# A change to a kernel

A Trainium2 kernel in Tile. Each change is traced through the code before it is run; then its result is given, and at the end why.

## The inputs

From the reference program:

~~~python
D_MODEL = 1024
BATCH = 1
SEQ = 256
DEPTH = 2
N_MIXERS = 2
N_HEADS = 16
HEAD_DIM = D_MODEL // N_HEADS
MOBA_BLOCK = 256
MOBA_TOPK = 3
Q_CHUNK = 32
ROPE_THETA = 10000.0
CONV_WIDTH = 3
D_FF = 2816
RMS_EPS = 1e-6
NEG_INF = -1e30
N_CONV_LAYERS = (DEPTH + 1) // 2
N_ATTN_LAYERS = DEPTH // 2
kernel_name = "hybrid_shortconv_moba_convffn"
_drawn_inputs = setup_inputs
def setup_inputs(seed: int = 0) -> dict:
    key = jax.random.key(seed)
    ks = jax.random.split(key, 16)
    D = D_MODEL
    f32 = jnp.float32
    def nrm(k, shape, scale):
        return jax.random.normal(k, shape, dtype=f32) * scale
    return {
        "x": nrm(ks[0], (BATCH, SEQ, D), 1.0),
        "mix_norm": 1.0 + nrm(ks[1], (DEPTH, D), 0.02),
        "sc_w_in": nrm(ks[2], (N_CONV_LAYERS, D, 3 * D), D ** -0.5),
        "sc_w_conv": nrm(ks[3], (N_CONV_LAYERS, CONV_WIDTH, D), CONV_WIDTH ** -0.5),
        "sc_w_out": nrm(ks[4], (N_CONV_LAYERS, D, D), D ** -0.5),
        "moba_w_qkv": nrm(ks[5], (N_ATTN_LAYERS, D, 3 * D), D ** -0.5),
        "moba_w_o": nrm(ks[6], (N_ATTN_LAYERS, D, D), D ** -0.5),
        "ffn_norm": 1.0 + nrm(ks[7], (DEPTH, D), 0.02),
        "ffn_w_up": nrm(ks[8], (DEPTH, D, 2 * D_FF), D ** -0.5),
        "ffn_w_conv": nrm(ks[9], (DEPTH, CONV_WIDTH, 2 * D_FF), CONV_WIDTH ** -0.5),
        "ffn_w_down": nrm(ks[10], (DEPTH, D_FF, D), D_FF ** -0.5),
        "final_norm": 1.0 + nrm(ks[11], (D,), 0.02),
    }
def setup_inputs(seed=0):
    import zlib
    import numpy as np
    out = dict(_drawn_inputs(seed))
    spreads = {}
    factors = {'ffn_norm': 3.469, 'final_norm': 2.827}
    for name, (base, spread) in spreads.items():
        noise = np.random.default_rng([zlib.crc32(name.encode()), seed]).standard_normal(out[name].shape)
        drawn = base * np.exp(spread * noise) if base else spread * noise
        out[name] = __import__('jax').numpy.asarray(drawn.astype(out[name].dtype))
    for name, factor in factors.items():
        out[name] = (out[name] * factor).astype(out[name].dtype)
    return out
~~~

## The kernel

This version passes the check below.

~~~python
from contextlib import ExitStack
import numpy as np
import concourse.bass as bass
import concourse.tile as tile
from concourse import mybir
from concourse._compat import with_exitstack
F32 = mybir.dt.float32
F32R = mybir.dt.float32r
AF = mybir.ActivationFunctionType
ALU = mybir.AluOpType
P = 128
D = 1024
T = 256
DFF = 2816
NH = 16
HD = 64
ND = D // P
NF = DFF // P
EPS = 1e-6
NEG = -1e30
U = 1024
LAG_MIX = 3
LAG_FFN = 4
NG = 4
GROUPS = 4
LOADS = 4
SPLITS = 5
NBIG = 14
NT = 10
LINE = 128
INPUTS_AT = {0: 0, "out": 0, 1: 0, "down0": 0, 2: 0, "o": 0, 3: 0, "down1": 0}
NPS = 7
WARM = 8
FIRST = [(0, ((0, 0),)), (0, ((0, 1), (0, 2)))]
FIRST += [(k, tuple((j, i) for i in range(3))) for k, j in ((0, 1), (1, 0), (1, 1))]
FIRST += [(k, tuple((j, i) for j in range(2) for i in range(3))) for k in range(2, ND)]
def weight_plan():
    plan = [("first", n) for n in range(len(FIRST))]
    for j in range(ND):
        if j > 1:
            plan += [("in", 0, 1, j), ("in", 0, 2, j), ("in", 0, 0, j)]
        if j >= LAG_MIX:
            plan.append(("out", 0, j - LAG_MIX))
    plan += [("out", 0, j) for j in range(ND - LAG_MIX, ND)]
    for layer in range(2):
        if layer == 1:
            for g in range(GROUPS):
                plan += [(n, g, half) for n in "qk" for half in range(2)]
                if g in (0, GROUPS - 1):
                    plan += [("v", g // 2, c) for c in range(4)]
            plan += [("o", m) for m in range(ND)]
        for j in range(NF):
            plan += [("up", layer, 0, j), ("up", layer, 1, j)]
            if j >= LAG_FFN:
                plan.append(("down", layer, j - LAG_FFN))
        plan += [("down", layer, j) for j in range(NF - LAG_FFN, NF)]
    return plan
PLAN = weight_plan()
INDEX = {k: i for i, k in enumerate(PLAN)}
NU = len(PLAN)
def weights_at(u, part):
    n = PLAN[u]
    if n[0] == "v" or n[:2] == ("down", 1):
        return 64
    if n[0] == "up" and n[1] == 1 and n[3] > LAG_FFN:
        return 16 if part == "lo" else 48
    second = {"first": n[1] % 2, "in": n[2:3] == (2,), "out": True, "down": False, "up": n[2:3] == (1,)}
    return 16 if second.get(n[0], n[-1] % 2) else 48
WIDTH = [P * len(FIRST[k[1]][1]) if k[0] == "first" else U for k in PLAN]
CHUNKS = [[0, 1, 2, 3, 4], [5, 6], [7, 8], [9, 10]]
while CHUNKS[-1][-1] + 1 < NU:
    _s = CHUNKS[-1][-1] + 1
    CHUNKS.append(list(range(_s, min(_s + 2, NU))))
CHUNK_OF = {u: (c, sum(WIDTH[v] for v in us if v < u)) for c, us in enumerate(CHUNKS) for u in us}
CHUNK_WIDTH = [sum(WIDTH[u] for u in us) for us in CHUNKS]
CHUNK_START = [P * sum(CHUNK_WIDTH[:c]) for c in range(len(CHUNKS))]
class InOrder:
    def __init__(self, tc, engine):
        self.tc, self.engine, self.last = tc, engine, None
    def __getattr__(self, name):
        f = getattr(self.engine, name)
        def call(*args, **kw):
            r = f(*args, **kw)
            if self.last is not None:
                self.tc.add_manual_dep(
                    r.ins,
                    self.last.name,
                    mybir.DependencyInfo(
                        mybir.DependencyClass.NoSync, mybir.DependencyReason.DATA
                    ),
                    reason="issue order",
                )
            self.last = r.ins
            return r
        return call
@with_exitstack
def trunk(ctx: ExitStack, tc: tile.TileContext, x, wall, small, ropes, masks, final, out):
    nc = tc.nc
    V, S, G, E, Q = (
        InOrder(tc, e) for e in (nc.vector, nc.scalar, nc.gpsimd, nc.tensor, nc.sync)
    )
    cp = ctx.enter_context(tc.tile_pool(name="cp", bufs=1))
    wp = ctx.enter_context(tc.tile_pool(name="wp", bufs=LOADS))
    ap_ = ctx.enter_context(tc.tile_pool(name="act", bufs=2))
    pp = ctx.enter_context(tc.tile_pool(name="pp", bufs=4, space=bass.MemoryType.PSUM))
    head = cp.tile([P, NG * ND + 2 * T], F32, name="head")
    gn_c = head[:, : NG * ND]
    xt = [head[:, NG * ND :].rearrange("p (a t) -> p a t", a=2)]
    xt += [cp.tile([P, 2, T], F32, name=f"xt{i}") for i in range(1, 4)]
    sm = cp.tile([P, 3 * ND + 2 * 3 * 2 * NF], F32, name="sm")
    rope = cp.tile([P, 3, T], F32, name="rope")
    mk = cp.tile([P, P + T], F32, name="mk")
    ones = cp.tile([P, P], F32, name="ones")
    eps = cp.tile([P, 80], F32, name="eps")[:, 0:1]
    ones_r = cp.tile([P, P + 80], F32R, name="ones_r")[:, :P]
    def line(pool, w, off=0, dtype=F32, **kw):
        return pool.tile([P, -(-(off + w) // LINE) * LINE], dtype, **kw)[:, off : off + w]
    def gain(i, m):
        return gn_c[:, i * ND + m : i * ND + m + 1]
    def mix_tap(t, j):
        o = t * ND + j
        return sm[:, o : o + 1]
    def ffn_tap(layer, t, half, j):
        o = 3 * ND + ((layer * 3 + t) * 2 + half) * NF + j
        return sm[:, o : o + 1]
    state = {"dma": 0, "split": 0}
    raw, hi, lo = {}, {}, {}
    def load_chunk():
        c = state["dma"]
        state["dma"] += 1
        w = CHUNK_WIDTH[c]
        raw[c] = wp.tile([P, w], F32, name=f"raw{c}", tag="raw", bufs=LOADS)
        s = CHUNK_START[c]
        src = wall[s : s + P * w].rearrange("(p f) -> p f", p=P)
        cuts = [CHUNK_OF[u][1] for u in CHUNKS[c]] + [w] if c < 4 else [0, w]
        for a, b in zip(cuts, cuts[1:]):
            Q.dma_start(raw[c][:, a:b], src[:, a:b])
    def load_x(queue, a, b):
        o = NG * ND + 2 * T
        if b <= o:
            queue.dma_start(head[:, a:b], x[:, a:b])
        else:
            dst = xt[1 + (a - o) // (2 * T)]
            queue.dma_start(dst, x[:, a:b].rearrange("p (a t) -> p a t", a=2))
    def split_next():
        u = state["split"]
        if u >= NU:
            return
        state["split"] += 1
        c, o = CHUNK_OF[u]
        while state["dma"] <= min(c + LOADS - 1, len(CHUNKS) - 1):
            load_chunk()
        w = WIDTH[u]
        src = raw[c][:, o : o + w]
        at = {n: weights_at(u, n) for n in ("hi", "lo")}
        hi[u], lo[u] = (
            line(wp, U + 127 - at[n], at[n], F32R, name=f"{n}{u}", tag=n, bufs=SPLITS)[:, :w]
            for n in ("hi", "lo")
        )
        if u < 2:
            V.tensor_copy(hi[u], src)
            if u == 0:
                scaled(0, (0,), nm0)
                split_next()
                for v, part in ((0, src), (1, raw[0][:, P : 3 * P])):
                    V.tensor_sub(lo[v], part, hi[v].bitcast(F32))
            return
        S.activation(hi[u], src, AF.Copy)
        V.tensor_sub(lo[u], src, hi[u].bitcast(F32))
    def unit(key):
        u = INDEX[key]
        while state["split"] <= u:
            split_next()
        return hi[u], lo[u]
    tasks = []
    def spawn(*gens):
        tasks.extend(gens)
    def slot(splits=1):
        for _ in range(splits):
            split_next()
        for g in sorted(tasks, key=lambda g: g.__name__ == "rotate"):
            if next(g, StopIteration) is StopIteration:
                tasks.remove(g)
    def bank(name, tag="b"):
        return pp.tile([P, 2, T], F32, name=name, tag=tag, bufs=4)
    class Norm:
        def __init__(self):
            self.xh, self.xl, self.sq, self.total = [None] * ND, [None] * ND, [], None
    def xslice(m):
        return xt[m // 2][:, m % 2, :]
    def square(i, pair, nm):
        nm.sq.append(pair_tile(f"sq{i}_{pair}"))
        S.activation(nm.sq[-1], xt[pair], AF.Square)
    def sum_squares(i, nm, early=False):
        if early:
            a = nm.sq[0]
            for pair in range(1, 4):
                V.tensor_add(a, a, nm.sq[pair])
                yield
        else:
            a, b, c, d = nm.sq
            V.tensor_add(a, a, b)
            V.tensor_add(c, c, d)
            yield
            V.tensor_add(a, a, c)
        total = half_tile(f"total{i}")
        V.tensor_add(total, a[:, 0, :], a[:, 1, :])
        nm.total = [
            ap_.tile([P, T], F32R, name=f"total{c}{i}", tag=f"total{c}", bufs=1) for c in "hl"
        ]
        V.tensor_copy(nm.total[0], total)
        V.tensor_sub(nm.total[1], total, nm.total[0].bitcast(F32))
    def scaled(i, ms, nm):
        for m in ms:
            xh, xl = (
                line(ap_, T, INPUTS_AT[i], F32R, name=f"x{c}{i}_{m}", tag=f"x{c}{m}", bufs=1)
                for c in "hl"
            )
            S.activation(xh, xslice(m), AF.Copy, scale=gain(i, m))
            V.scalar_tensor_tensor(
                xl, xslice(m), gain(i, m), xh.bitcast(F32), op0=ALU.mult, op1=ALU.subtract
            )
            nm.xh[m], nm.xl[m] = xh, xl
    def prep(i, pair, nm, splits=2):
        scaled(i, (2 * pair, 2 * pair + 1), nm)
        if pair:
            square(i, pair - 1, nm)
        if pair == 3:
            square(i, pair, nm)
            sums = sum_squares(i, nm)
            next(sums)
            for _ in range(splits):
                split_next()
            next(sums, None)
    def table(func):
        t = line(ap_, 1, name="table", tag="table", bufs=1)
        S.activation(t, ones[:, 0:1], func)
    def finish_norm(i, nm, squared=False, cols=False, tag="b"):
        ps = bank(f"ss{i}", tag=tag)
        for part, total in enumerate(nm.total):
            kw = {"start": False, "stop": part == 1, "skip_group_check": True}
            E.matmul(ps[:, 0, :], ones_r, total, **{**kw, "start": part == 0})
            for t in range(2 if cols else 0):
                E.matmul(
                    ps[:, 1, 2 * t : 2 * t + 2], total[:, t * P : (t + 1) * P], ones_r[:, 0:2], **kw
                )
        n = T + 4 if cols else T
        rms = line(ap_, T + 4, name=f"rms{i}", tag="rms", bufs=1)
        ss = ps.rearrange("p a t -> p (a t)")[:, :n]
        S.activation(rms[:, :n], ss, AF.Sqrt, bias=eps, scale=1.0 / D)
        nm.r = line(ap_, T + 4, name=f"rstd{i}", tag="rstd", bufs=2)
        V.reciprocal(nm.r[:, :n], rms[:, :n])
        if squared:
            nm.r2 = ap_.tile([P, T], F32, name=f"rstd2{i}", tag="rstd2", bufs=1)
            V.tensor_mul(nm.r2, nm.r[:, :T], nm.r[:, :T])
    def passes(dst, w, a, start, stop):
        wh, wl = w
        ah, al = a
        kw = {"skip_group_check": True}
        E.matmul(dst, wh, ah, start=start, stop=False, **kw)
        E.matmul(dst, wh, al, start=False, stop=False, **kw)
        E.matmul(dst, wl, ah, start=False, stop=stop, **kw)
    def project(dst, w, nm, ks=range(ND), start=True):
        wh, wl = w
        for k in ks:
            s = slice(k * P, (k + 1) * P)
            passes(
                dst, (wh[:, s], wl[:, s]), (nm.xh[k], nm.xl[k]), start=start and k == 0, stop=k == ND - 1
            )
    class Accum:
        def __init__(self, name):
            self.b = [bank(f"{name}{i}", tag="a") for i in range(4)]
        def add(self, key, a, first, last, ms=range(ND)):
            wh, wl = unit(key)
            for m in ms:
                s = slice(m * P, (m + 1) * P)
                passes(
                    self.b[m // 2][:, m % 2, :],
                    (wh[:, s], wl[:, s]),
                    a,
                    start=first and m % 2 == 0,
                    stop=last,
                )
        def finish(self, keys, parts, then):
            for pair in range(4):
                for m in (2 * pair, 2 * pair + 1):
                    for n, (key, a) in enumerate(zip(keys, parts)):
                        self.add(key, a, False, n == len(keys) - 1, [m])
                V.tensor_add(xt[pair], xt[pair], self.b[pair])
                if pair:
                    then(pair - 1)
            then(3)
    class TokenAccum:
        def __init__(self, name):
            self.b = [
                [bank(f"{name}{t}{h}", tag="a").rearrange("p a t -> p (a t)") for h in range(2)]
                for t in range(2)
            ]
        def seed(self):
            for t in range(2):
                for m in range(ND):
                    E.matmul(
                        self.b[t][m // 4][:, m % 4 * P : (m % 4 + 1) * P],
                        xslice(m)[:, t * P : (t + 1) * P],
                        ident,
                        is_transpose=True,
                        start=m % 4 == 0,
                        stop=False,
                        skip_group_check=True,
                    )
        def add(self, key, a, first, last, ts=range(2), cols=((0, 512), (512, D))):
            if first:
                self.seed()
            wh, wl = unit(key)
            kw = {"skip_group_check": True}
            for t in ts:
                ah, al = (v[:, t * P : (t + 1) * P] for v in a)
                for c0, c1 in cols:
                    s = slice(c0, c1)
                    dst = self.b[t][c0 // 512][:, c0 % 512 : c0 % 512 + c1 - c0]
                    E.matmul(dst, ah, wh[:, s], start=False, stop=False, **kw)
                    E.matmul(dst, al, wh[:, s], start=False, stop=False, **kw)
                    E.matmul(dst, ah, wl[:, s], start=False, stop=last, **kw)
        def finish(self, keys, parts, then):
            for t in range(2):
                norm = self.norm(t)
                next(norm)
                for cols in ((0, 512), (512, D)):
                    for n, (key, a) in enumerate(zip(keys, parts)):
                        self.add(key, a, False, n == len(keys) - 1, [t], [cols])
                    next(norm)
        def norm(self, t):
            ss, rms, r = (
                ap_.tile([P, 4], F32, name=f"{n}4_{t}", tag=f"{n}4", bufs=2)
                for n in ("ss", "rms", "r")
            )
            of = [pair_tile(f"of{t}{h}").rearrange("p a t -> p (a t)") for h in range(2)]
            sq = pair_tile(f"sq4_{t}").rearrange("p a t -> p (a t)")
            sums = dict(scale=D**-0.5)
            a, b = self.b[t]
            yield
            S.activation(sq, a, AF.Square, accum_out=ss[:, 0:1], **sums)
            V.tensor_mul(of[0], a, gain_row[:, 0:512])
            V.tensor_scalar(ss[:, 2:3], ss[:, 0:1], EPS, None, op0=ALU.add)
            yield
            S.activation(sq, b, AF.Square, accum_out=ss[:, 1:2], **sums)
            S.activation(rms[:, 0:1], ss[:, 1:2], AF.Sqrt, bias=ss[:, 2:3])
            V.reciprocal(r[:, 0:1], rms[:, 0:1])
            rows = out[t * P : (t + 1) * P]
            S.activation(of[0], of[0], AF.Copy, scale=r[:, 0:1])
            (S if t else Q).dma_start(rows[:, 0:512], of[0])
            V.scalar_tensor_tensor(
                of[1], b, r[:, 0:1], gain_row[:, 512:D], op0=ALU.mult, op1=ALU.mult
            )
            Q.dma_start(rows[:, 512:D], of[1])
            yield
    def split_act(h, l, v):
        S.activation(h, v, AF.Copy)
        V.tensor_sub(l, v, h.bitcast(F32))
    def half_tile(name):
        return ap_.tile([P, T], F32, name=name, tag="t", bufs=NT)
    def pair_tile(name):
        return ap_.tile([P, 2, T], F32, name=name, tag="big", bufs=NBIG)
    def split_tiles(name, kind):
        return tuple(
            line(ap_, T, INPUTS_AT[kind], F32R, name=name + c, tag="ps" + c, bufs=NPS) for c in "hl"
        )
    def taps(y, src, w):
        S.activation(y, src, AF.Copy, scale=w(2))
        V.scalar_tensor_tensor(y[:, 1:], src[:, : T - 1], w(1), y[:, 1:], op0=ALU.mult, op1=ALU.add)
        V.scalar_tensor_tensor(y[:, 2:], src[:, : T - 2], w(0), y[:, 2:], op0=ALU.mult, op1=ALU.add)
    V.memset(ones, 1.0)
    V.memset(eps, EPS)
    V.tensor_copy(ones_r, ones)
    o = NG * ND
    load_chunk()
    load_x(S, 0, o + T)
    load_x(S, o + T, o + 2 * T)
    load_x(Q, o + 2 * T, o + 4 * T)
    load_chunk()
    load_x(Q, o + 4 * T, o + 6 * T)
    load_chunk()
    load_x(Q, o + 6 * T, o + 8 * T)
    load_chunk()
    Q.dma_start(sm, small)
    ident = mk[:, 0:P]
    causal1 = mk[:, P : P + T]
    causal0 = causal1[:, P:T]
    table(AF.Sqrt)
    nm0 = nm = Norm()
    busy = bank("busy", tag="a")
    for _ in range(WARM):
        E.matmul(busy[:, 0, :P], ones, ones, start=True, stop=True)
    ys = {}
    def mix_cv(j, cv_ps, out_y):
        cn, cv, y = (half_tile(f"{n}{j}") for n in ("cn", "cv", "y"))
        V.tensor_mul(cn, cv_ps[:, 0, :], nm0.r2)
        V.tensor_mul(cv, cv_ps[:, 1, :], cn)
        yield
        taps(y, cv, lambda t: mix_tap(t, j))
        G.tensor_mul(y, y, nm0.r[:, :T])
        out_y.append(y)
    def mix_b(j, b_ps, in_y, wait=1):
        for _ in range(wait):
            yield
        yb = half_tile(f"yb{j}")
        V.tensor_mul(yb, b_ps[:, 0, :], in_y[0])
        yield
        ys[j] = split_tiles(f"ys{j}", "out")
        split_act(*ys[j], yb)
    firsts = [(bank(f"cv{j}", tag="a"), bank(f"b{j}", tag="a")) for j in range(2)]
    sums = sum_squares(0, nm, True)
    for n, (k, cols) in enumerate(FIRST):
        if k and cols[0] == (0, 0):
            scaled(0, (k,), nm)
            if k % 2 == 0:
                square(0, k // 2 - 1, nm)
            if k in (5, 7):
                next(sums)
        wh, wl = unit(("first", n))
        for w, x_ in ((wh, nm.xh[k]), (wh, nm.xl[k]), (wl, nm.xh[k])):
            for c, (j, i) in enumerate(cols):
                E.matmul(
                    firsts[j][i // 2][:, i % 2, :],
                    w[:, c * P : (c + 1) * P],
                    x_,
                    start=k == 0 and w is wh and x_ is nm.xh[k] and i != 1,
                    stop=k == 7 and w is wl,
                    skip_group_check=True,
                )
    square(0, 3, nm)
    for _ in sums:
        pass
    for _ in range(3):
        split_next()
    finish_norm(0, nm, squared=True)
    for j, (cv_ps, b_ps) in enumerate(firsts):
        box = []
        spawn(mix_cv(j, cv_ps, box), mix_b(j, b_ps, box, 2 + j))
    for j in range(2, ND):
        cv_ps, b_ps, box = bank(f"cv{j}"), bank(f"b{j}"), []
        project(cv_ps[:, 0, :], unit(("in", 0, 1, j)), nm)
        slot(1 + (j == 3))
        project(cv_ps[:, 1, :], unit(("in", 0, 2, j)), nm, start=False)
        spawn(mix_cv(j, cv_ps, box))
        slot()
        project(b_ps[:, 0, :], unit(("in", 0, 0, j)), nm)
        spawn(mix_b(j, b_ps, box))
        slot()
        if j >= LAG_MIX:
            if j == LAG_MIX:
                acc = Accum("mo")
            acc.add(("out", 0, j - LAG_MIX), ys[j - LAG_MIX], j == LAG_MIX, False)
            slot()
    for j in range(ND - LAG_MIX, ND - 2):
        acc.add(("out", 0, j), ys[j], False, False)
        slot()
    while tasks:
        slot(0)
    nm = Norm()
    acc.finish(
        [("out", 0, j) for j in (ND - 2, ND - 1)],
        [ys[j] for j in (ND - 2, ND - 1)],
        lambda pair: prep(1, pair, nm),
    )
    def ffn(layer, nm, i, then):
        acc, ps = (TokenAccum if then is None else Accum)(f"fo{layer}"), {}
        gus = {}
        def whole(j):
            gn, y = pair_tile(f"gn{layer}_{j}"), pair_tile(f"gy{layer}_{j}")
            s, p = half_tile(f"s{layer}_{j}"), half_tile(f"p{layer}_{j}")
            V.tensor_mul(gn, gus[j], nm.r[:, None, :T].to_broadcast([P, 2, T]))
            yield
            for h in range(2):
                taps(y[:, h, :], gn[:, h, :], lambda t: ffn_tap(layer, t, h, j))
            yield
            S.activation(s, y[:, 0, :], AF.Silu)
            V.tensor_mul(p, s, y[:, 1, :])
            yield
            ps[j] = split_tiles(f"ps{layer}_{j}", f"down{layer}")
            split_act(*ps[j], p)
        for j in range(NF):
            if layer == 0 and j == 2:
                Q.dma_start(rope, ropes)
                Q.dma_start(mk, masks)
            gu = gus[j] = bank(f"gu{layer}_{j}")
            wg, wu = unit(("up", layer, 0, j)), unit(("up", layer, 1, j))
            if j == 0:
                for ks in ((0, 1), (2, 3), (4, 5), (6, 7)):
                    project(gu[:, 0, :], wg, nm, ks)
                    project(gu[:, 1, :], wu, nm, ks, start=False)
                slot()
                slot()
            else:
                project(gu[:, 0, :], wg, nm)
                slot()
                project(gu[:, 1, :], wu, nm, start=False)
                if j == 1:
                    finish_norm(i, nm)
                    table(AF.Silu)
                    spawn(whole(0))
                spawn(whole(j))
                slot()
            if j >= LAG_FFN:
                acc.add(("down", layer, j - LAG_FFN), ps[j - LAG_FFN], j == LAG_FFN, False)
                slot()
        for j in range(NF - LAG_FFN, NF - 2):
            acc.add(("down", layer, j), ps[j], False, False)
            slot()
        while tasks:
            slot(0)
        table(AF.Sqrt)
        acc.finish(
            [("down", layer, j) for j in (NF - 2, NF - 1)],
            [ps[j] for j in (NF - 2, NF - 1)],
            then,
        )
    nm2 = Norm()
    ffn(0, nm, 1, lambda pair: prep(2, pair, nm2))
    nm = nm2
    vt = [cp.tile([P, NH, HD], F32, name=f"vt{t}") for t in range(2)]
    qkr, probs, pts, os_, held = {}, {}, {}, {}, []
    def rotate(n, g, i, ps):
        a, b = pair_tile(f"{n}a{g}"), pair_tile(f"{n}b{g}")
        V.tensor_mul(a, ps[0][:, i : i + 1, :].to_broadcast([P, 2, T]), rope[:, 1:3, :])
        yield
        V.tensor_mul(b, ps[1][:, i : i + 1, :].to_broadcast([P, 2, T]), rope[:, 0:2, :])
        V.tensor_add(a, a, b)
        qkr[n, g] = a
    def group(g):
        ps = [bank(f"qk{g}_0"), None]
        for i, n in enumerate("qk"):
            if g == 0 and i == 0:
                ps[1] = bank(f"qk{g}_1")
                units = [unit((n, g, half)) for half in range(2)]
                for ks in ((0, 1), (2, 3), (4, 5), (6, 7)):
                    for half in range(2):
                        project(ps[half][:, 0, :], units[half], nm, ks)
            for half in range(2):
                if ps[half] is None:
                    ps[half] = bank(f"qk{g}_{half}")
                if g or i:
                    project(ps[half][:, i, :], unit((n, g, half)), nm, start=i == 0)
                if half == 0:
                    (held.append if g == 0 else spawn)(rotate(n, g, i, ps))
                slot()
                yield
    def v_stage(half):
        vps = [bank(f"v{half}_{t}").rearrange("p a t -> p (a t)") for t in range(2)]
        for c in range(4):
            wh, wl = unit(("v", half, c))
            for k2 in range(2):
                k = 2 * c + k2
                s = slice(k2 * 512, (k2 + 1) * 512)
                for t in range(2):
                    ts_ = slice(t * P, (t + 1) * P)
                    kw = {"skip_group_check": True}
                    E.matmul(vps[t], nm.xh[k][:, ts_], wh[:, s], start=k == 0, stop=False, **kw)
                    E.matmul(vps[t], nm.xl[k][:, ts_], wh[:, s], start=False, stop=False, **kw)
                    E.matmul(vps[t], nm.xh[k][:, ts_], wl[:, s], start=False, stop=k == 7, **kw)
            if c == 3:
                spawn(evac_v(half, vps))
            slot()
            yield
    def evac_v(half, vps):
        for t in range(2):
            S.activation(
                vt[t][:, half * 8 : half * 8 + 8, :],
                vps[t].rearrange("p (h d) -> p h d", d=HD),
                AF.Copy,
                scale=nm.r[:, T + 2 * t : T + 2 * t + 1],
            )
        yield
    SPANS = ((0, T, 1), (T, T + P, 0))
    def scores(g):
        q, k = qkr.pop(("q", g)), qkr.pop(("k", g))
        ps = [bank(f"s{g}_{h}", tag="a").rearrange("p a t -> p (a t)") for h in range(4)]
        for half in range(2):
            for c0, c1, t in SPANS:
                for h in range(4):
                    rows = slice(32 * h, 32 * h + 32)
                    E.matmul(
                        ps[h][:, c0:c1],
                        q[rows, half, t * P : (t + 1) * P],
                        k[rows, half, : c1 - c0],
                        start=half == 0 and t == 1,
                        stop=half == 1,
                        skip_group_check=True,
                    )
        spawn(softmax(g, ps))
    def softmax(g, ps):
        sm = [pair_tile(f"sm{g}_{h}").rearrange("p a t -> p (a t)") for h in range(4)]
        mx, nmx, sums, inv = (
            line(ap_, 8, name=f"{n}{g}", tag=n) for n in ("mx", "nmx", "sums", "inv")
        )
        parts = [(2 * h + t, h, slice(c0, c1)) for h in range(4) for c0, c1, t in SPANS]
        for c, h, cols in parts:
            V.tensor_tensor_reduce(
                sm[h][:, cols], ps[h][:, cols], causal1 if c % 2 else causal0,
                op0=ALU.add, op1=ALU.max, scale=1.0, scalar=NEG, accum_out=mx[:, c : c + 1],
            )
            if c % 4 == 2:
                two = slice(2 * h - 2, 2 * h + 2)
                V.tensor_scalar(nmx[:, two], mx[:, two], -(HD**-0.5), None, op0=ALU.mult)
        yield
        for c, h, cols in parts:
            v = sm[h][:, cols]
            S.activation(
                v, v, AF.Exp, bias=nmx[:, c : c + 1], scale=HD**-0.5, accum_out=sums[:, c : c + 1]
            )
        if g == 0:
            yield
        V.reciprocal(inv, sums)
        for c, h, cols in parts:
            v = sm[h][:, cols]
            V.tensor_scalar(v, v, inv[:, c : c + 1], None, op0=ALU.mult)
        probs[g] = sm
    def transpose(g):
        sm = probs.pop(g)
        pts[g] = []
        for h in range(4):
            pt = bank(f"pt{g}_{h}", tag="a").rearrange("p a t -> p (a t)")
            E.transpose(pt[:, 0:P], sm[h][:, T : T + P], ident)
            E.transpose(pt[:, P:T], sm[h][:, 0:P], ident)
            E.transpose(pt[:, T : T + P], sm[h][:, P:T], ident)
            sb = pair_tile(f"ptsb{g}_{h}").rearrange("p a t -> p (a t)")[:, : T + P]
            S.activation(sb, pt[:, : T + P], AF.Copy)
            pts[g].append(sb)
    def values(g, now=False):
        pt = pts.pop(g)
        o = bank(f"o{g}")
        for e in range(2):
            for t in range(2):
                for h in (2 * e, 2 * e + 1):
                    E.matmul(
                        o[h % 2 * HD : (h % 2 + 1) * HD, e, t * P : T],
                        vt[t][:, 4 * g + h, :],
                        pt[h][:, T * t : T * t + (T if t == 0 else P)],
                        start=e == 0 and t == 0,
                        stop=t == 1,
                        skip_group_check=True,
                    )
        hl = [
            line(ap_, 2 * T, INPUTS_AT["o"], F32R, name=f"o{c}{g}", tag=f"o{c}{g}", bufs=1)
            .rearrange("p (a t) -> p a t", a=2)
            for c in "hl"
        ]
        for e in range(2):
            os_[2 * g + e] = tuple(v[:, e, :] for v in hl)
        def split_values():
            split_act(*hl, o)
            yield
        spawn(split_values())
        if now:
            next(tasks[-1])
    def stage(*gens):
        for g in gens:
            yield from g
    steps = stage(group(0), v_stage(0))
    for n, _ in enumerate(steps):
        if n == 2:
            finish_norm(2, nm, cols=True)
            V.tensor_mul(rope, rope, nm.r[:, None, :T].to_broadcast([P, 3, T]))
            spawn(*held)
            table(AF.Exp)
        if n == 7:
            scores(0)
    for g in range(1, GROUPS):
        last = g == GROUPS - 1
        steps = stage(group(g), *([v_stage(1)] if last else []))
        for n, _ in enumerate(steps):
            if n == 0 and g > 1:
                scores(g - 1)
                values(g - 2)
            if n == 3:
                transpose(g - 1)
            if n == 4:
                scores(g)
    transpose(GROUPS - 1)
    values(GROUPS - 2, True)
    def part(m, ps, ks):
        wh, wl = unit(("o", m))
        for k in ks:
            s = slice(k * P, (k + 1) * P)
            passes(
                ps[:, m % 2, :],
                (wh[:, s], wl[:, s]),
                os_[k],
                start=m % 2 == 0 and k == 0,
                stop=k == ND - 1,
            )
    nm = Norm()
    for pair in range(4):
        ps = bank(f"ao{pair}")
        if pair == 0:
            part(0, ps, range(4))
            values(GROUPS - 1, True)
            part(0, ps, (4, 5))
            part(1, ps, range(6))
            slot()
            part(0, ps, (6, 7))
            part(1, ps, (6, 7))
            table(AF.Sqrt)
            slot()
        else:
            for m in (2 * pair, 2 * pair + 1):
                part(m, ps, range(ND))
                slot()
        V.tensor_add(xt[pair], xt[pair], ps)
        prep(3, pair, nm, splits=0)
    gain_row = cp.tile([P, D], F32, name="gain_row")
    Q.dma_start(gain_row, final.to_broadcast([P, D]))
    ffn(1, nm, 3, None)
def shape_constants():
    half = HD // 2
    inv = np.float32(10000.0) ** (-np.arange(half, dtype=np.float32) / np.float32(half))
    ang = np.arange(T, dtype=np.float32)[:, None] * inv.astype(np.float32)[None, :]
    cos, sin = np.cos(ang).T, np.sin(ang).T
    c4, s4 = np.concatenate([cos] * 4, 0), np.concatenate([sin] * 4, 0)
    ropes = np.stack([-s4, c4, s4], 1).astype(np.float32)
    masks = np.zeros((P, P + T), np.float32)
    masks[:, :P] = np.eye(P)
    row, col = np.arange(P)[:, None], np.arange(P)[None, :]
    masks[:, 2 * P : 3 * P] = np.where(col <= row, 0.0, NEG)
    return ropes, masks
def kernel(**inputs):
    import concourse.bacc as bacc
    from concourse.bass_utils import run_bass_kernel_spmd
    a = {k: np.asarray(v) for k, v in inputs.items()}
    def columns(w, c):
        return w[:, c].reshape(ND, P, len(c)).transpose(1, 0, 2)
    def head_columns(base, g, half):
        h = base + 4 * g * HD + np.arange(4 * HD).reshape(4, 2, HD // 2)
        return h[:, half].reshape(-1)
    def weight(key):
        kind = key[0]
        if kind == "first":
            k, cols = FIRST[key[1]]
            w = a["sc_w_in"][0].reshape(ND, P, 3, ND, P)[k][:, [1, 2, 0]]
            return np.stack([w[:, i, j] for j, i in cols], 1)
        if kind == "in":
            return columns(a["sc_w_in"][0], key[2] * D + key[3] * P + np.arange(P))
        if kind == "out":
            return a["sc_w_out"][0][key[2] * P : (key[2] + 1) * P]
        if kind == "up":
            return columns(a["ffn_w_up"][key[1]], key[2] * DFF + key[3] * P + np.arange(P))
        if kind == "down":
            return a["ffn_w_down"][key[1]][key[2] * P : (key[2] + 1) * P]
        if kind == "v":
            w = a["moba_w_qkv"][0][:, 2 * D + key[1] * 512 : 2 * D + (key[1] + 1) * 512]
            return w.reshape(ND, P, 512)[2 * key[2] : 2 * key[2] + 2].transpose(1, 0, 2)
        if kind in "qk":
            return columns(a["moba_w_qkv"][0], head_columns(D * "qk".index(kind), *key[1:]))
        return columns(a["moba_w_o"][0], key[1] * P + np.arange(P))
    units = [np.ascontiguousarray(weight(k)).reshape(P, -1) for k in PLAN]
    wall = np.concatenate(
        [np.concatenate([units[u] for u in us], 1).reshape(-1) for us in CHUNKS]
    )
    gains = np.stack([a["mix_norm"][0], a["ffn_norm"][0], a["mix_norm"][1], a["ffn_norm"][1]])
    small = np.concatenate(
        [a["sc_w_conv"][0].reshape(3 * ND, P), a["ffn_w_conv"].reshape(2 * 3 * 2 * NF, P)]
    ).T
    ropes, masks = shape_constants()
    x = a["x"][0].T.reshape(ND, P, T).transpose(1, 0, 2).reshape(P, ND * T)
    arrays = {
        "x": np.concatenate([gains.reshape(NG * ND, P).T, x], 1),
        "wall": wall,
        "small": small,
        "ropes": ropes,
        "masks": masks,
        "final": a["final_norm"].reshape(1, D),
    }
    arrays = {k: np.ascontiguousarray(v) for k, v in arrays.items()}
    nc = bacc.Bacc("TRN2", target_bir_lowering=False, num_devices=1)
    args = [
        nc.dram_tensor(n, v.shape, mybir.dt.from_np(v.dtype), kind="ExternalInput").ap()
        for n, v in arrays.items()
    ]
    args.append(nc.dram_tensor("out", (T, D), F32, kind="ExternalOutput").ap())
    with tile.TileContext(nc) as tc:
        trunk(tc, *args)
    r = run_bass_kernel_spmd(nc, [arrays], core_ids=[0])
    got = np.asarray(r.results[0]["out"])
    return np.ascontiguousarray(got.reshape(1, T, D))
~~~

## The check

Each version is built for the chip and then run in the instruction-level simulator with its race detector on. The run must end, and the outputs must be finite and agree with the reference within bounds. A version can fail by a data race, a semaphore race, a deadlock, NaN or inf, wrong values, a read of memory that it has not written, or a refusal by the build. The simulator fills memory that was never written with NaN and refuses most reads of bytes that still belong to an earlier tile. Tile gives a tile its slot at its first write; tiles of one tag take their slots in the order in which the code first writes them, while other ready work may be reordered; a deadlock over slots is found when the kernel is built. The race detector takes semaphore waits and drains, with what follows from them, as order. Queue order serves between TensorE's matmuls and transposes, except in the row-tile case below; on another engine it does not order a compute instruction's write after an earlier compute instruction's read, whatever the distance. It also counts as data races, when nothing orders them, two engines on one PSUM bank and 32-partition quadrant, reads included; two matmuls from different row tiles of one tiling mode into one bank and quadrant; and two Pool instructions in which different Q7 cores both read or both write the same 16 partitions, the cores being counted from each operand's start partition. A wait on an engine's compute instruction covers its earlier compute instructions. Most reads of SBUF or PSUM bytes last written under another tensor's name are refused, padding included.

## Change 1, to the kernel above

~~~diff
--- before.py
+++ after.py
@@ -676,8 +676,8 @@
                 transpose(g - 1)
             if n == 4:
                 scores(g)
+                values(g - 1)
     transpose(GROUPS - 1)
-    values(GROUPS - 2, True)
     def part(m, ps, ks):
         wh, wl = unit(("o", m))
         for k in ks:
~~~

### Trace

1. The diff has one hunk with two edits, one in the attention loop and one after it.
 - Edit 1 adds `values(g - 1)` after `scores(g)` under `if n == 4:`. It touches `pts[g-1]`, `vt[0]`, `vt[1]`, a tag "b" bank `o{g-1}`, and the tiles `o{h,l}{g-1}`.
 - Edit 2 drops `values(GROUPS - 2, True)` after the loop, with its `next(tasks[-1])`.

2. Which trips reach n == 4? `group(g)` yields once per (i, half), four times, so n runs 0..3. Only for g = 3 does `[v_stage(1)] if last` append four more yields, so n runs 0..7. The added line therefore runs once, at g = 3, n = 4, as `values(2)`. The removed call was also `values(2)`. Each group still gets one call: values(0) at g=2 n=0, values(1) at g=3 n=0, values(2) at g=3 n=4, and values(3) in the `pair == 0` branch. `pts.pop(g)` is not called twice for any group.

3. Does `pts[2]` exist then? At g = 3, n = 3, `transpose(g - 1)` is transpose(2). It pops `probs[2]` and fills `pts[2]` with four `ptsb2_h` tiles. `probs[2]` comes from softmax(2), spawned by `scores(2)` at n = 0. The slots of n = 1 and n = 2 carry it through its yields, as before the change. The probability operand is written ahead of the read.

4. Is there a bank for `o2`? Tag "b" first writes around here run qk3_0 (n=0), o1 (values(1) at n=0), qk3_1 (n=1), v1_0 and v1_1 (first written in n = 4's v_stage step), then o2. With `bufs=4`, o2 takes the slot of qk3_0. Its readers are the first step of each rotate(·,3): q's is spawned at n=0, k's at n=2, both ahead of n=4's `scores(3)`, which pops those results. Nothing releasing qk3_0 needs o2, so no slot cycle forms here.

5. The other operand is `vt[t][:, 4 * g + h, :]`. With g = 2 and h = 0..3 the heads are 8, 9, 10, 11, for t = 0 and t = 1. Who writes those columns? The only writer of `vt` is `evac_v`: `vt[t][:, half * 8 : half * 8 + 8, :]`. Half 0 writes heads 0..7, half 1 writes heads 8..15.

6. When does evac_v(1) get issued? `v_stage(1)` has c = 0..3 at n = 4..7. `if c == 3: spawn(evac_v(half, vps))` comes before the slot of n = 7, which runs its activations. At n = 4 only c = 0 has been projected: k = 0 and 1 out of eight. `vps` is still a partial sum, and no evac_v(1) exists in `tasks`.
 The code order is therefore values(2) at n = 4, then the writes of heads 8..15 at n = 7.

7. Could reordering or Tile's dependencies repair that? Dependencies follow code order, so the later evac_v(1) becomes a write after the matmul's read and waits for it. TensorE order is fixed by `InOrder`, and values(2)'s matmuls precede those of c = 1..3, which evac_v(1) needs. On every schedule, the read precedes the write.

8. What do the bytes hold? `vt` comes from `cp`, with its own names `vt0`, `vt1` and bufs=1. evac_v(0) gave each tile its slot, but bytes for heads 8..15 (1024 floats per partition, upper 512) have no writer so far. They are not leftovers of another version of `vt`; they are simply never written, so NaN-filled. values(2) reads 4 heads by 64 columns of that in both tiles.
 In the previous version the call came after n = 7, so the half-1 write stood ahead of it.

9. Consequence: `o2` would be NaN and `split_act(*hl, o)` would carry it into os_[4] and os_[5], then into every `part`. This follows from the unwritten read, which is met first at the matmul.

10. Remaining places. `split_values` for group 2 is now run at the n = 5 slot rather than by `now`; os_[4], os_[5] are consumed only after values(3), so their writes come first. The `o` bank writes keep the previous partition halves and start flags. Tile shapes and SBUF totals are unchanged. values(3) still reads heads 12..15 after n = 7, which is in order.

11. Weighing: slots, banks and probabilities close. The read of vt heads 8..11 at g = 3, n = 4, three steps before their only writer, is certain on every schedule. The forecast is a failure by reading memory never written, with the NaN that follows from it the only close alternative label.

Verdict before the run: it reads memory that it has not written, or goes out of bounds (chance of passing: 2 in 100).

### Result

The version read memory that it had not written, or went out of bounds.

~~~text
RuntimeError: Attempt to read data for sbuf tensor vt0_3711 (id: 542) accessed memory that's uninitialized
~~~

## Why change 1 failed

Another version passed the same check. Against the failing version:

~~~diff
--- before.py
+++ after.py
@@ -125,23 +125,28 @@
         return sm[:, o : o + 1]
     state = {"dma": 0, "split": 0}
     raw, hi, lo = {}, {}, {}
-    def load_chunk():
+    def load_chunk(queue=None):
         c = state["dma"]
         state["dma"] += 1
         w = CHUNK_WIDTH[c]
         raw[c] = wp.tile([P, w], F32, name=f"raw{c}", tag="raw", bufs=LOADS)
+        if queue is None:
+            load_part(Q, c, 0, w)
+    def load_part(queue, c, a, b):
         s = CHUNK_START[c]
-        src = wall[s : s + P * w].rearrange("(p f) -> p f", p=P)
-        cuts = [CHUNK_OF[u][1] for u in CHUNKS[c]] + [w] if c < 4 else [0, w]
-        for a, b in zip(cuts, cuts[1:]):
-            Q.dma_start(raw[c][:, a:b], src[:, a:b])
-    def load_x(queue, a, b):
-        o = NG * ND + 2 * T
-        if b <= o:
-            queue.dma_start(head[:, a:b], x[:, a:b])
+        src = wall[s : s + P * CHUNK_WIDTH[c]].rearrange("(p f) -> p f", p=P)
+        queue.dma_start(raw[c][:, a:b], src[:, a:b])
+    def load_unit(queue, u):
+        c, o = CHUNK_OF[u]
+        load_part(queue, c, o, o + WIDTH[u])
+    def load_x(queue, *ks):
+        o = NG * ND
+        a, b = o + ks[0] * T if ks[0] else 0, o + (ks[-1] + 1) * T
+        if ks[-1] < 2:
+            dst = head[:, a:b]
         else:
-            dst = xt[1 + (a - o) // (2 * T)]
-            queue.dma_start(dst, x[:, a:b].rearrange("p (a t) -> p a t", a=2))
+            dst = xt[ks[0] // 2][:, ks[0] % 2 : ks[-1] % 2 + 1, :].rearrange("p a t -> p (a t)")
+        queue.dma_start(dst, x[:, a:b])
     def split_next():
         u = state["split"]
         if u >= NU:
@@ -372,16 +377,25 @@
     V.memset(ones, 1.0)
     V.memset(eps, EPS)
     V.tensor_copy(ones_r, ones)
-    o = NG * ND
-    load_chunk()
-    load_x(S, 0, o + T)
-    load_x(S, o + T, o + 2 * T)
-    load_x(Q, o + 2 * T, o + 4 * T)
-    load_chunk()
-    load_x(Q, o + 4 * T, o + 6 * T)
-    load_chunk()
-    load_x(Q, o + 6 * T, o + 8 * T)
-    load_chunk()
+    for _ in range(4):
+        load_chunk("by unit")
+    load_unit(Q, 0)
+    load_x(S, 0)
+    load_unit(S, 1)
+    load_unit(Q, 2)
+    load_x(Q, 1)
+    load_unit(Q, 3)
+    load_unit(Q, 4)
+    load_x(Q, 2)
+    load_unit(Q, 5)
+    load_x(Q, 3)
+    load_unit(Q, 6)
+    load_x(Q, 4, 5)
+    load_unit(Q, 7)
+    load_unit(Q, 8)
+    load_x(Q, 6, 7)
+    load_unit(Q, 9)
+    load_unit(Q, 10)
     Q.dma_start(sm, small)
     ident = mk[:, 0:P]
     causal1 = mk[:, P : P + T]
@@ -676,8 +690,8 @@
                 transpose(g - 1)
             if n == 4:
                 scores(g)
-                values(g - 1)
     transpose(GROUPS - 1)
+    values(GROUPS - 2, True)
     def part(m, ps, ks):
         wh, wl = unit(("o", m))
         for k in ks:
~~~

The message names `vt0`, read while uninitialized. The only writer of `vt` is `evac_v`, through `vt[t][:, half * 8 : half * 8 + 8, :]`, so heads 8..15 are written by `evac_v(1)`. That is spawned under `if c == 3`, the fourth step of `v_stage(1)`, which is n = 7 of group 3.

The added `values(g - 1)` under `if n == 4:` runs once, at g = 3, as `values(2)`. It reads `vt[t][:, 4 * g + h, :]`, heads 8..11, when only c = 0 has been projected. The first such matmul (e = 0, t = 0, h = 0) reads head 8 of `vt[0]`, likely the refused one. `InOrder` also keeps these matmuls ahead of those for c = 1..3, which `evac_v(1)` needs, so no schedule helps.

The repair drops the added line and restores `values(GROUPS - 2, True)` after the loop, where n = 7 is past. That cures it; the other lines that differ rearrange the loads of the weights and x and do not touch `vt`, and the first kernel, which has the same call after the loop, passed too. The deciding rule is the code's own order of write and read; the simulator enforces it. A chip would be harmed: the code gives those columns no earlier writer, so `o2` would use whatever SBUF held (not run).

The trace in hindsight. Steps 5 and 6 decided it: heads 8..11 are read at n = 4, while their only writer is issued in the n = 7 slot. Recounted: `group(3)` yields at n = 0..3 and `v_stage(1)` at n = 4..7. `vt` has 16 × 64 = 1024 floats per partition, half of them unwritten then. In tag "b", counted in order of first write, qk3_0, o1, qk3_1 and v1_0 take the four slots, v1_1 reuses that of o1 and o2 that of qk3_0. The conclusion of step 4 stands, since qk3_0 is read by the first step of each rotate in the n = 0 and n = 2 slots, and o1 by `split_values` in the n = 1 slot, none of which needs o2.

The message settles that the build finished without a slot deadlock, as step 4 argued, and that the unwritten read is met before any NaN in an output, the alternative left open in step 11.

To carry over. When a consumer call moves earlier in a loop that interleaves generators, find which step spawns the writer of each slice it reads, here the second half of `vt`; an earlier write to the other half of the same tile covers nothing.
